# A change to a kernel

A Trainium2 kernel in Tile for eight cores. Each change is traced through the code before it is run; then its result is given, and at the end why.

## The inputs

From the reference program:

~~~python
D_MODEL = 1024
BATCH = 1
SEQ = 512
DEPTH = 1
HEAD_DIM = 64
N_HEADS_SB = 8
N_HEADS_FOX = 8
D_SB = N_HEADS_SB * HEAD_DIM
D_FOX = N_HEADS_FOX * HEAD_DIM
D_FF = 2816
CONV_WIDTH = 3
Q_BLOCK = 128
LN_EPS = 1e-5
DEEPNORM_ALPHA = (2.0 * DEPTH) ** 0.25
DEEPNORM_BETA = (8.0 * DEPTH) ** -0.25
FORGET_BIAS_MEAN = 3.0
SPLIT_SIZES = (D_SB, D_SB, D_SB, D_FOX, D_FOX, D_FOX, N_HEADS_FOX, D_MODEL, D_MODEL)
SPLIT_POINTS = tuple(int(v) for v in np.cumsum(SPLIT_SIZES)[:-1])
N_IN = int(sum(SPLIT_SIZES))
kernel_name = 'hybrid_stickbreak_fox_convglu_deepnorm'
_drawn_inputs = setup_float32
def setup_float32(seed: int = 0) -> dict:
    key = jax.random.key(0)
    ks = jax.random.split(key, 16)
    f32 = jnp.float32
    x = jax.random.normal(ks[0], (BATCH, SEQ, D_MODEL), f32)
    col_scale = np.ones((N_IN,), np.float32)
    bounds = (0,) + SPLIT_POINTS + (N_IN,)
    for idx in (2, 5):
        col_scale[bounds[idx]:bounds[idx + 1]] = DEEPNORM_BETA
    bias_offset = np.zeros((N_IN,), np.float32)
    bias_offset[bounds[6]:bounds[7]] = FORGET_BIAS_MEAN
    w_in = jax.random.normal(ks[1], (DEPTH, D_MODEL, N_IN), f32) * D_MODEL ** -0.5 * jnp.asarray(col_scale)
    b_in = 0.02 * jax.random.normal(ks[2], (DEPTH, N_IN), f32) + jnp.asarray(bias_offset)
    w_proj_sb = jax.random.normal(ks[3], (DEPTH, D_SB, D_MODEL), f32) * D_SB ** -0.5 * DEEPNORM_BETA
    w_proj_fox = jax.random.normal(ks[4], (DEPTH, D_FOX, D_MODEL), f32) * D_FOX ** -0.5 * DEEPNORM_BETA
    w_out = jax.random.normal(ks[5], (DEPTH, D_MODEL, D_MODEL), f32) * D_MODEL ** -0.5 * DEEPNORM_BETA
    ln1_g = 1.0 + 0.02 * jax.random.normal(ks[6], (DEPTH, D_MODEL), f32)
    ln1_b = 0.02 * jax.random.normal(ks[7], (DEPTH, D_MODEL), f32)
    w_up = jax.random.normal(ks[8], (DEPTH, D_MODEL, 2 * D_FF), f32) * D_MODEL ** -0.5
    w_conv = jax.random.normal(ks[9], (DEPTH, CONV_WIDTH, D_FF), f32) * CONV_WIDTH ** -0.5
    b_conv = 0.02 * jax.random.normal(ks[10], (DEPTH, D_FF), f32)
    w_down = jax.random.normal(ks[11], (DEPTH, D_FF, D_MODEL), f32) * D_FF ** -0.5 * DEEPNORM_BETA
    ln2_g = 1.0 + 0.02 * jax.random.normal(ks[12], (DEPTH, D_MODEL), f32)
    ln2_b = 0.02 * jax.random.normal(ks[13], (DEPTH, D_MODEL), f32)
    return {'x': x, 'w_in': w_in, 'b_in': b_in, 'w_proj_sb': w_proj_sb,
            'w_proj_fox': w_proj_fox, 'w_out': w_out, 'ln1_g': ln1_g, 'ln1_b': ln1_b,
            'w_up': w_up, 'w_conv': w_conv, 'b_conv': b_conv, 'w_down': w_down,
            'ln2_g': ln2_g, 'ln2_b': ln2_b}
def setup_float32(seed=0):
    import zlib
    import numpy as np
    out = dict(_drawn_inputs(seed))
    spreads = {}
    factors = {'ln1_b': 2.741, 'b_conv': 8.0, 'ln2_g': 2.892, 'ln2_b': 2.747}
    for name, (base, spread) in spreads.items():
        noise = np.random.default_rng([zlib.crc32(name.encode()), seed]).standard_normal(out[name].shape)
        drawn = base * np.exp(spread * noise) if base else spread * noise
        out[name] = __import__('jax').numpy.asarray(drawn.astype(out[name].dtype))
    for name, factor in factors.items():
        out[name] = (out[name] * factor).astype(out[name].dtype)
    return out
def setup_inputs():
    return {k: jnp.asarray(v).astype(jnp.bfloat16) for k, v in setup_float32(0).items()}
~~~

## The kernel

This version passes the check below.

~~~python
from concourse import mybir
import concourse.bass as bass
from concourse.libnrt import PhysicalAddress, get_dma_mask_from_physical, logical_to_physical_core_id
from contextlib import ExitStack
G8 = [list(range(8))]
ALPHA = 2.0 ** 0.25
EPS = 1e-5
NEG = -1e30
BF = mybir.dt.bfloat16
F32 = mybir.dt.float32
ACTF = mybir.ActivationFunctionType
ALU = mybir.AluOpType
ENG = mybir.EngineType
FW = [128, 128, 96]
CORES = ("core_a", "core_b", "hbm")
def input_shard_spec():
    return {"w_conv": (None, None, CORES), "b_conv": (None, CORES)}
def kernel(tc, ins, outs):
    nc = tc.nc
    x, out = ins["x"][0], outs[0][0]
    w_in, b_in = ins["w_in"][0], ins["b_in"]
    with (
        tc.sbuf_pool(name="sb", bufs=1) as sb,
        tc.psum_pool(name="ps", bufs=1) as pp,
        tc.manual_schedule(engines={ENG.PE, ENG.DVE, ENG.Activation, ENG.SP}),
        ExitStack() as ctx,
    ):
        def ps(bank, shape=(128, 512), dt=F32):
            return pp.tile(list(shape), dt, tag=f"b{bank}", name=f"ps{bank}")
        def wcols(p, base, n, mul):
            return w_in[:, bass.ds(p * mul + base, n)].rearrange("(t p) c -> p t c", p=128)
        xs = sb.tile([128, 4, 1024], BF, name="xs", tag="xs")
        pa = nc.scalar.partition_id()
        for c in range(3):
            nc.sync.dma_start(out=xs[:, c, :], in_=x[c * 128:(c + 1) * 128, :])
        pid = nc.sync.partition_id()
        rr = sb.tile([4, 128], BF, name="rr")
        bf = sb.tile([128, 1], BF, name="bf")
        bvb = sb.tile([128, 128], BF, name="bvb")
        wf = sb.tile([128, 8, 1], BF, name="wf")
        wqk = sb.tile([128, 8, 2, 2, 64], BF, name="wqk")
        wv = sb.tile([128, 8, 128], BF, name="wv")
        wg = sb.tile([128, 8, 256], BF, name="wg")
        def load_qk(eng, p, h):
            for qk in range(2):
                eng.dma_start(out=wqk[:, :, h, qk, :], in_=wcols(p, (h * 3 + qk) * 512, 64, 64))
        def load_bqk(h):
            nc.sync.dma_start(
                out=rr[h:h + 1, :].rearrange("o (i c) -> o i c", i=2),
                in_=b_in[0:1, 1536 * h:1536 * h + 1024].rearrange("o (i c) -> o i c", i=2)[:, :, bass.ds(pid * 64, 64)],
            )
        load_qk(nc.scalar, pa, 0)
        nc.sync.dma_start(out=xs[:, 3, :], in_=x[384:512, :])
        nc.sync.dma_start(out=wf[:], in_=wcols(pid, 3072, 1, 1))
        load_qk(nc.sync, pid, 1)
        load_bqk(0)
        load_bqk(1)
        nc.sync.dma_start(
            out=rr[2:4, :], in_=b_in[0:1, bass.ds(pid * 256 + 3080, 256)].rearrange("o (t c) -> (o t) c", t=2)
        )
        nc.sync.dma_start(out=bf[:], in_=b_in[0:1, bass.ds(pid + 3072, 1)].to_broadcast([128, 1]))
        for h in range(2):
            nc.sync.dma_start(
                out=bvb[:, 64 * h:64 * h + 64],
                in_=b_in[0:1, bass.ds(pid * 64 + 1024 + 1536 * h, 64)].to_broadcast([128, 64]),
            )
        for h in range(2):
            nc.sync.dma_start(out=wv[:, :, h * 64:(h + 1) * 64], in_=wcols(pid, (h * 3 + 2) * 512, 64, 64))
        nc.sync.dma_start(out=wg[:], in_=wcols(pid, 3080, 256, 256))
        wp = [sb.tile([128, 4, 1024], BF, name=f"wp{h}", tag=f"wp{h}") for h in range(2)]
        for h, nm in ((0, "w_proj_sb"), (1, "w_proj_fox")):
            nc.sync.dma_start(out=wp[h][:], in_=ins[nm][0].rearrange("(p t) n -> p t n", t=4))
        xr = sb.tile([128, 512], BF, name="xr")
        for h in range(2):
            nc.sync.dma_start(out=xr[64 * h:64 * h + 64, :], in_=x[bass.ds(pid * 64, 64), 512 * h:512 * h + 512])
        lnp = sb.tile([128, 2, 512], BF, name="lnp")
        lnw = sb.tile([8, 512], BF, name="lnw")
        lnr = sb.tile([16, 128], BF, name="lnr")
        cw = sb.tile([4, 352], BF, name="cw")
        def gate_on(d, dep):
            tc.add_manual_dep(
                d.ins, dep.ins.name, mybir.DependencyInfo(mybir.DependencyClass.Sync, mybir.DependencyReason.DATA),
                reason="bulk load behind an exchange",
            )
        wout = sb.tile([128, 2, 4, 1024], BF, name="wout")
        wup = sb.tile([128, 8, 2, 352], BF, name="wup")
        wd = sb.tile([128, 8, 3, 1024], BF, name="wd")
        wdv = ins["w_down"][0].rearrange("(r f) n -> f r n", r=8)
        wov = ins["w_out"][0].rearrange("(i a p) n -> a p i n", a=2, p=128)
        def load_wout(dep, a, i0, i1):
            d = nc.sync.dma_start(out=wout[:, a, i0:i1, :], in_=wov[a][:, i0:i1, :])
            if dep is not None:
                gate_on(d, dep)
        def load_wd(dep, j, hs):
            for h in hs:
                d = nc.sync.dma_start(
                    out=wd[0:FW[j], 2 * h:2 * h + 2, j, :], in_=wdv[j * 128:j * 128 + FW[j], 2 * h:2 * h + 2, :]
                )
                if dep is not None:
                    gate_on(d, dep)
        load_wout(None, 0, 0, 2)
        load_wout(None, 0, 2, 4)
        load_wout(None, 1, 0, 1)
        def const(name, dt, base_val, sel=None, eng=nc.gpsimd):
            t = sb.tile([128, 128], dt, name=name)
            eng.memset(t[:], base_val)
            if sel is not None:
                op, fill, step, mult = sel
                nc.gpsimd.affine_select(
                    out=t[:], in_=t[:], compare_op=op, fill=fill, base=0, pattern=[[step, 128]], channel_multiplier=mult
                )
            return t
        wz = sb.tile([128, 512], BF, name="wz")
        nc.vector.memset(wz[:], 0.0)
        ident = const("ident", BF, 0.0, (ALU.not_equal, 1.0, -1, 1), nc.vector)
        tri_neg = const("tri_neg", BF, -1.0, (ALU.is_ge, 0.0, -1, 1), nc.vector)
        neg1 = const("neg1", BF, -1.0, None, nc.vector)
        m_sb = const("m_sb", BF, 0.0, (ALU.is_gt, NEG, 1, -1), nc.vector)
        m_fq = const("m_fq", BF, 0.0, (ALU.is_ge, NEG, -1, 1), nc.vector)
        s32 = const("s32", BF, 1.0 / 32)
        ones = sb.tile([128, 512], BF, name="ones")
        nc.gpsimd.memset(ones[:], 1.0)
        zf = sb.tile([128, 512], F32, name="zf")
        nc.gpsimd.memset(zf[:], 0.0)
        pairm = const("pairm", F32, 0.0, (ALU.not_equal, 0.5, -1, 1))
        for b in (64, -64):
            nc.gpsimd.affine_select(
                out=pairm[:], in_=pairm[:], compare_op=ALU.not_equal, fill=0.5, base=b, pattern=[[-1, 128]],
                channel_multiplier=1,
            )
        sel = sb.tile([8, 4, 2, 64], BF, name="sel")
        nc.gpsimd.memset(sel[:], 0.0)
        nc.gpsimd.affine_select(
            out=sel[:], in_=sel[:], compare_op=ALU.not_equal, fill=1.0, base=0, pattern=[[-2, 4], [-1, 2], [0, 64]],
            channel_multiplier=1,
        )
        nc.gpsimd.dma_start(out=cw[0:3, :], in_=ins["w_conv"][0])
        nc.gpsimd.dma_start(out=cw[3:4, :], in_=ins["b_conv"][:, :])
        for i, nm in enumerate(("ln1_g", "ln1_b")):
            nc.gpsimd.dma_start(out=lnr[8 * i:8 * i + 8, :], in_=ins[nm].rearrange("a (m p) -> (a m) p", p=128))
        for i, nm in enumerate(("ln1_g", "ln1_b", "ln2_g", "ln2_b")):
            nc.gpsimd.dma_start(out=lnw[2 * i:2 * i + 2, :], in_=ins[nm].rearrange("a (h n) -> (a h) n", h=2))
        fat = sb.tile([128, 2, 8, 256], BF, name="fat")
        fa = [fat[:, h] for h in range(2)]
        nc.gpsimd.memset(fat[:], 0.0)
        eps = sb.tile([128, 1], F32, name="eps")
        nc.vector.memset(eps[:], EPS)
        eps4 = sb.tile([128, 1], F32, name="eps4")
        nc.vector.memset(eps4[:], 4.0 * EPS)
        dum = sb.tile([128, 8], F32, name="dum")
        def preload(func, col):
            nc.scalar.activation(dum[:, col:col + 1], eps[:], func)
        preload(ACTF.Softplus, 0)
        def warm(bank, n):
            w = ps(bank)
            for _ in range(n):
                nc.tensor.matmul(w[:], wz[:, 0:128], wz[:], start=True, stop=True)
        warm(7, 5)
        xT = sb.tile([128, 4, 8, 128], BF, name="xT")
        qkp = [[ps(5), ps(6)], None]
        qT = sb.tile([128, 512], BF, name="qT")
        kT = sb.tile([128, 512], BF, name="kT")
        def trans(c):
            for a in range(2):
                tp = ps(2 * (c % 2) + a, (128, 4, 128), BF)
                for k in range(4):
                    nc.tensor.transpose(tp[:, k, :], xs[:, c, (4 * a + k) * 128:(4 * a + k + 1) * 128], ident[:])
                (nc.scalar.copy if a == 0 else nc.vector.tensor_copy)(xT[:, c, 4 * a:4 * a + 4, :], tp[:])
        fq = ps(4)
        fhl = [sb.tile([128, 512], BF, name=f"fhl{i}") for i in range(2)]
        def forget_parts():
            for k in range(8):
                g = k % 4
                nc.tensor.matmul(
                    fq[32 * g:32 * g + 32, :], wf[:, k, :].to_broadcast([128, 32]), xT[:, :, k, :], start=(k < 4), stop=(k >= 4),
                    skip_group_check=True,
                )
        def forget_split():
            nc.scalar.copy(fhl[0][:], fq[:])
            nc.vector.tensor_tensor(fhl[1][:], fq[:], fhl[0][:], ALU.subtract)
        def qk_mm(h, ks, c=None):
            cs = slice(0, 512) if c is None else slice(128 * c, 128 * c + 128)
            for k in ks:
                for i in range(2):
                    nc.tensor.matmul(
                        qkp[h][i][64 * i:64 * i + 64, cs], wqk[:, k, h, i, :], xT[:, :, k, :] if c is None else xT[:, c, k, :],
                        start=(k == 0), stop=(k == 7),
                    )
        def qk_out(h):
            nc.vector.tensor_scalar(
                qT[64 * h:64 * h + 64, :], qkp[h][0][0:64, :], bc[0:64, h:h + 1], 0.125, ALU.add, ALU.mult
            )
            nc.scalar.activation(kT[64 * h:64 * h + 64, :], qkp[h][1][64:128, :], ACTF.Identity, bias=bc[64:128, h:h + 1])
        trans(0)
        trans(1)
        trans(2)
        warm(7, 2)
        qk_mm(0, range(8), 0)
        qk_mm(0, range(8), 1)
        trans(3)
        qk_mm(0, range(8), 2)
        bcp = ps(7, (128, 4), BF)
        nc.tensor.transpose(bcp[:], rr[:], ident[0:4, 0:4])
        bc = sb.tile([128, 4], F32, name="bc")
        nc.vector.tensor_copy(bc[:], bcp[:])
        nbf = sb.tile([128, 1], F32, name="nbf")
        nc.vector.tensor_scalar(nbf[:], bf[:], -1.0, None, ALU.mult)
        hb = sb.tile([128, 2], F32, name="hb")
        nc.vector.tensor_scalar(hb[:], bc[:, 2:4], 0.5, None, ALU.mult)
        qk_mm(0, range(8), 3)
        qk_out(0)
        qkp[1] = [ps(5), ps(6)]
        zsb = [ps(0), ps(1), ps(2, (128, 256))]
        spt = [sb.tile([128, w], BF, name=f"sp{i}") for i, w in enumerate((512, 512, 256))]
        pst = [sb.tile([128, w], BF, name=f"psb{i}") for i, w in enumerate((512, 512, 256))]
        LOC = [(0, 0), (1, 0), (2, 0), (1, 384)]
        FLOC = {3: (0, 0), 2: (1, 0), 1: (2, 0), 0: (1, 384)}
        def blk(ts, j, a=0, b=None):
            t, o = LOC[j]
            return ts[t][:, o + a:o + (512 - 128 * j if b is None else b)]
        def fblk(i, a=0):
            t, o = FLOC[i]
            return zqb[t][:, o + a:o + 128 * (i + 1)]
        for j in (0, 1, 2, 3):
            nc.tensor.matmul(blk(zsb, j, 0, 128), ident[:], m_sb[:], start=(j != 3), stop=False, skip_group_check=True)
        forget_parts()
        forget_split()
        for j in (0, 1, 3, 2):
            nc.tensor.matmul(
                blk(zsb, j), kT[0:64, 128 * j:128 * j + 128], qT[0:64, 128 * j:512], start=False, stop=True, skip_group_check=True
            )
        qk_mm(1, range(0, 2))
        fp_ = ps(3)
        for i in range(2):
            nc.tensor.matmul(fp_[:], s32[:], fhl[i][:], start=(i == 0), stop=(i == 1))
        for i in range(3):
            nc.scalar.activation(spt[i][:], zsb[i][:], ACTF.Softplus)
        lsp = sb.tile([128, 512], F32, name="lsp")
        nc.scalar.activation(lsp[:], fp_[:], ACTF.Softplus, scale=-1.0, bias=nbf[:])
        ncum = sb.tile([128, 512], F32, name="ncum")
        nc.vector.tensor_tensor_scan(ncum[:], lsp[:], zf[:], 0.0, ALU.add, ALU.add)
        qk_mm(1, range(2, 8))
        qk_out(1)
        preload(ACTF.Exp, 1)
        vp = [ps(b, (128, 2, 128)) for b in (5, 6)]
        vv = sb.tile([128, 4, 128], BF, name="vv")
        def v_mm(c):
            o = vp[c // 2][:, c % 2, :]
            for k in range(8):
                nc.tensor.matmul(o, xT[:, c, k, :], wv[:, k, :], start=(k == 0), stop=(k == 7))
        for j in range(4):
            nc.tensor.matmul(blk(zsb, j), tri_neg[:], blk(spt, j), start=False, stop=(j == 3), skip_group_check=True)
            for jj in range(j + 1, 4):
                nc.tensor.matmul(
                    blk(zsb, j, 128 * (jj - j)), neg1[:], blk(spt, jj), start=False, stop=(jj == 3), skip_group_check=True
                )
        zqb = [ps(4), ps(7), ps(3, (128, 256))]
        for i in (3, 2, 1, 0):
            nc.tensor.matmul(fblk(i, 128 * i), ident[:], m_fq[:], start=(i != 0), stop=False, skip_group_check=True)
        for i in (3, 2, 0, 1):
            nc.tensor.matmul(
                fblk(i), qT[64:128, 128 * i:128 * i + 128], kT[64:128, 0:128 * (i + 1)], start=False, stop=True,
                skip_group_check=True,
            )
        zc = sb.tile([128, 4, 512], F32, name="zc")
        nmx = sb.tile([128, 4], F32, name="nmx")
        den = sb.tile([128, 4], F32, name="den")
        rden = sb.tile([128, 4], F32, name="rden")
        pf = sb.tile([128, 4, 512], BF, name="pf")
        def fox_max(i):
            W = 128 * (i + 1)
            nc.vector.tensor_tensor_reduce(
                zc[:, i, 0:W], fblk(i), ncum[:, 0:W], -1.0, 3e38, ALU.add, ALU.min, accum_out=nmx[:, i:i + 1]
            )
            nc.scalar.activation(
                pf[:, i, 0:W], zc[:, i, 0:W], ACTF.Exp, scale=-1.0, bias=nmx[:, i:i + 1], accum_out=den[:, i:i + 1]
            )
        def fox_norm(i):
            W = 128 * (i + 1)
            nc.vector.reciprocal(rden[:, i:i + 1], den[:, i:i + 1])
            nc.vector.tensor_scalar(pf[:, i, 0:W], pf[:, i, 0:W], rden[:, i:i + 1], None, ALU.mult)
        for c in range(4):
            v_mm(c)
        for i in (3, 2, 1, 0):
            fox_max(i)
        for i in range(3):
            nc.scalar.activation(pst[i][:], zsb[i][:], ACTF.Exp)
        for i in (3, 2, 1, 0):
            fox_norm(i)
        def v_out(h):
            nc.vector.tensor_tensor(
                vv[:, 2 * h:2 * h + 2, :], vp[h][:], bvb[:].rearrange("p (o c) -> p o c", o=1).to_broadcast([128, 2, 128]), ALU.add
            )
        for h in range(2):
            v_out(h)
        ptt = sb.tile([128, 4, 512], BF, name="ptt")
        ptb = [ps(4, (128, 7, 128), BF), ps(3, (128, 3, 128), BF)]
        PT0 = {3: (0, 0), 2: (0, 4), 1: (1, 0), 0: (1, 2)}
        def fox_t(i):
            t, o = PT0[i]
            for j in range(i + 1):
                nc.tensor.transpose(ptb[t][:, o + j, :], pf[:, i, 128 * j:128 * j + 128], ident[:])
        def fox_tc(i, cp):
            t, o = PT0[i]
            return cp(ptt[:, 0:i + 1, 128 * i:128 * i + 128], ptb[t][:, o:o + i + 1, :])
        ob = [ps(5)]
        oT = sb.tile([128, 512], BF, name="oT")
        gs = [sb.tile([128, 512], BF, name=f"gs{g}") for g in range(2)]
        def gate_mm(g, z, ks):
            for k in ks:
                nc.tensor.matmul(z[:], wg[:, k, 128 * g:128 * g + 128], xT[:, :, k, :], start=(k == 0), stop=(k == 7))
        gz = [ps(7), ps(0)]
        gate_mm(0, gz[0], range(0, 4))
        fox_t(3)
        fox_t(2)
        gate_mm(0, gz[0], range(4, 6))
        fox_t(1)
        fox_t(0)
        gate_mm(0, gz[0], range(6, 8))
        fox_tc(3, nc.vector.tensor_copy)
        fox_tc(2, nc.scalar.copy)
        fox_tc(1, nc.vector.tensor_copy)
        fox_tc(0, nc.vector.tensor_copy)
        for j in (0, 1, 3, 2):
            nc.tensor.matmul(
                ob[0][0:64, 128 * j:512], vv[:, j, 0:64], blk(pst, j), start=(j == 0), stop=(j == 2), skip_group_check=True
            )
        nc.scalar.activation(gs[0][:], gz[0][:], ACTF.Tanh, scale=0.5, bias=hb[:, 0:1])
        osb = nc.scalar.copy(oT[0:64, :], ob[0][0:64, :])
        for a in (1, 0):
            b = ps((3, 6)[a], (128, 256))
            for i in (2 * a + 1, 2 * a):
                for j in range(i + 1):
                    nc.tensor.matmul(
                        b[64:128, 128 * (i % 2):128 * (i % 2) + 128], vv[:, j, 64:128], ptt[:, j, 128 * i:128 * i + 128],
                        start=(j == 0), stop=(j == i), skip_group_check=True,
                    )
            cp_ = nc.vector.tensor_copy if a else nc.scalar.copy
            ofx = cp_(oT[64:128, 256 * a:256 * a + 256], b[64:128, :])
        gate_mm(1, gz[1], range(0, 8))
        gev = nc.scalar.activation(gs[1][:], gz[1][:], ACTF.Tanh, scale=0.5, bias=hb[:, 1:2])
        oa = [sb.tile([128, 4, 64], BF, name=f"oa{h}") for h in range(2)]
        ga = [sb.tile([128, 8, 64], BF, name=f"ga{g}") for g in range(2)]
        xgt = sb.tile([128, 4, 8, 2, 64], BF, name="xgt", tag="xs")
        ag = [sb.tile([128, 8, 64], BF, name=f"ag{j}") for j in range(3)]
        col = tc.collective(
            replica_groups=G8,
            shared_outs=[oa[0][:], oa[1][:], ga[0][:], ga[1][:], xgt[:]] + [a[0:w] for a, w in zip(ag, FW)], sems=11,
        )
        cc = ctx.enter_context(col)
        def send(dst, src, sem, **pat):
            inc = cc.remote_dma_broadcast_einops(dst, src, remote_sem=cc.sems[sem], **pat)
            cc.wait_inc(cc.sems[sem], inc, acquire=[dst])
        def send_g(g):
            send(ga[g][:], gs[g][:], 2 + g, rearrange="R p (S f) -> S p R f", sizes=dict(S=8))
        send_g(0)
        for h in (1, 0):
            send(oa[h][:], oT[64 * h:64 * h + 64, :], h, rearrange="R (p t) (S f) -> S (R p) t f", sizes=dict(t=4, S=8))
        send_g(1)
        load_wout(osb, 1, 1, 3)
        load_wout(gev, 1, 3, 4)
        for g in range(2):
            d = nc.sync.dma_start(
                out=wup[:, :, g, :],
                in_=ins["w_up"][0][:, bass.ds(pid * 352 + g * 2816, 352)].rearrange("(t p) c -> p t c", p=128),
            )
            gate_on(d, gev)
        load_wd(None, 0, range(1))
        ar = sb.tile([128, 512], F32, name="ar")
        nc.vector.tensor_scalar(ar[:], xr[:], 2.0 * ALPHA, None, ALU.mult)
        def hi_lo(t, name):
            hl = [sb.tile([128, 512], BF, name=f"{name}{i}", tag=f"rhl{i}") for i in range(2)]
            nc.vector.tensor_copy(hl[0][:], t[:])
            nc.vector.tensor_tensor(hl[1][:], t[:], hl[0][:], ALU.subtract)
            return hl
        arl = hi_lo(ar, "ar")
        cp = ps(5, (128, 32), BF)
        for j in range(3):
            nc.tensor.transpose(cp[0:FW[j], 4 * j:4 * j + 4], cw[:, 128 * j:128 * j + FW[j]], ident[0:4, 0:4])
        nc.tensor.transpose(cp[:, 12:28], lnr[:], ident[0:16, 0:16])
        pc = sb.tile([128, 28], F32, name="pc")
        for j in range(3):
            nc.vector.tensor_copy(pc[0:FW[j], 4 * j:4 * j + 4], cp[0:FW[j], 4 * j:4 * j + 4])
        nc.vector.tensor_copy(pc[:, 12:28], cp[:, 12:28])
        preload(ACTF.Sqrt, 2)
        mgh = sb.tile([128, 512], BF, name="mgh")
        mgs = sb.tile([128, 512], BF, name="mgs")
        mg = [sb.tile([128, 4, 64], BF, name=f"mg{a}") for a in range(2)]
        yp = {(1, 0): ps(3, (128, 4, 64)), (1, 1): ps(4, (128, 4, 64)), (0, 0): ps(1, (128, 4, 64)), (0, 1): ps(2, (128, 4, 64))}
        def merge(h, a):
            hs = slice(256 * a, 256 * a + 256)
            nc.vector.scalar_tensor_tensor(
                (mgh if h else mgs)[:, hs], ga[a][:, 4 * h:4 * h + 4, :].rearrange("p r f -> p (r f)"), 1.0,
                yp[h, a][:].rearrange("p m s -> p (m s)"), ALU.add, ALU.mult,
            )
        for a in range(2):
            for h in (1, 0):
                for i in range(4):
                    c0 = (2 * i + a) * 128
                    for t in range(4):
                        nc.tensor.matmul(yp[h, a][:, i, :], wp[h][:, t, c0:c0 + 128], oa[h][:, t, :], start=(t == 0), stop=(t == 3))
                merge(h, a)
            nc.vector.tensor_tensor(
                mg[a][:].rearrange("p m s -> p (m s)"), mgs[:, 256 * a:256 * a + 256], mgh[:, 256 * a:256 * a + 256], ALU.add
            )
        lb = [ps(5), ps(6)]
        def ln_row(i, b):
            nc.tensor.matmul(b[:], sel[:, i].rearrange("r h s -> r (h s)"), lnw[:], start=True, stop=True)
        for i in range(2):
            ln_row(i, lb[i])
        COLS = ((0, 384), (384, 512))
        def residual(banks, hl):
            for b, (c0, c1) in zip(banks, COLS):
                for i in range(2):
                    nc.tensor.matmul(
                        b[:], ident[:], hl[i][:, c0:c1], start=(i == 0), stop=False, skip_group_check=True
                    )
        def pairs(b, cs, lhs, rhs, last):
            for h in range(2):
                nc.tensor.matmul(
                    b[64 * h:64 * h + 64, :], lhs, rhs[:, 512 * h + cs[0]:512 * h + cs[1]], start=False, stop=last, skip_group_check=True
                )
        mp = [ps(7, (128, 384)), ps(0, (128, 128))]
        residual(mp, arl)
        for a in range(2):
            for b, cs in zip(mp, COLS):
                for i in range(4):
                    pairs(b, cs, mg[a][:, i, :], wout[:, a, i, :], a == 1 and i == 3)
        def ln_stats(banks, name, fill, sbank, scale):
            st = sb.tile([128, 2, 6], F32, name=f"st{name}")
            mv = sb.tile([128, 2], F32, name=f"mv{name}")
            for i, b in enumerate(banks):
                nc.vector.bn_stats(st[:, i, :], b[:])
            nc.vector.bn_aggr(mv[:], st[:].rearrange("p a b -> p (a b)"))
            warm(4, fill[0])
            sp_ = ps(sbank, (128, 2))
            nc.tensor.matmul(sp_[:], pairm[:], mv[:], start=True, stop=True)
            warm(4, fill[1])
            ms = sb.tile([128, 6], F32, name=f"ms{name}")
            nc.vector.tensor_tensor(ms[:, 2:3], mv[:, 0:1], sp_[:, 0:1], ALU.subtract)
            nc.vector.tensor_copy(ms[:, 0:1], sp_[:, 0:1])
            nc.vector.scalar_tensor_tensor(ms[:, 1:2], ms[:, 2:3], ms[:, 2:3], sp_[:, 1:2], ALU.mult, ALU.add)
            nc.scalar.activation(ms[:, 3:4], ms[:, 1:2], ACTF.Sqrt, bias=scale[:])
            return ms
        xt1 = [sb.tile([128, 2, 64], BF, name=f"xt1{h}") for h in range(4)]
        ms1 = ln_stats(mp, "1", (4, 6), 3, eps4)
        u1 = sb.tile([128, 512], BF, name="u1")
        zc1 = sb.tile([128, 384], BF, name="zc1")
        nc.vector.tensor_scalar(zc1[:], mp[0][:], ms1[:, 0:1], None, ALU.subtract)
        nc.vector.reciprocal(ms1[:, 4:5], ms1[:, 3:4])
        for kk in range(4):
            cs = slice(128 * kk, 128 * kk + 128)
            if kk < 3:
                nc.vector.tensor_scalar(u1[:, cs], zc1[:, cs], ms1[:, 4:5], None, ALU.mult)
            else:
                nc.vector.tensor_scalar(u1[:, cs], mp[1][:], ms1[:, 0:1], ms1[:, 4:5], ALU.subtract, ALU.mult)
        for kk in range(4):
            cs = slice(128 * kk, 128 * kk + 128)
            if kk == 0:
                tps = [ps(b, (128, 64), BF)[:] for b in (1, 2)]
                for h in range(2):
                    hs = slice(64 * h, 64 * h + 64)
                    nc.tensor.transpose(tps[h], u1[hs, cs], ident[hs, hs])
            else:
                tp = ps((1, 4, 3, 1)[kk], (128, 2, 64), BF)
                nc.tensor.transpose(tp[:].rearrange("p h s -> p (h s)"), u1[:, cs], ident[:])
                tps = [tp[:, h, :] for h in range(2)]
            for h in range(2):
                k = 4 * h + kk
                gc, bc = pc[:, 12 + k:13 + k], pc[:, 20 + k:21 + k]
                if (kk == 0 and h == 1) or kk in (1, 3):
                    x1e = nc.scalar.activation(xt1[kk][:, h, :], tps[h], ACTF.Identity, scale=gc, bias=bc)
                else:
                    nc.vector.tensor_scalar(xt1[kk][:, h, :], tps[h], gc, bc, ALU.mult, ALU.add)
            send(
                xgt[:, kk].rearrange("p r h s -> p r (h s)"), xt1[kk][:].rearrange("p h s -> p (h s)"), 4 + kk,
                repeat="R p f -> S p R f",
            )
        preload(ACTF.Gelu, 3)
        lb += [ps(7), ps(4)]
        for i in (2, 3):
            ln_row(i, lb[i])
        warm(0, 4)
        x1 = sb.tile([128, 512], F32, name="x1")
        nc.vector.tensor_tensor(x1[:], u1[:], lb[0][:], ALU.mult)
        nc.vector.tensor_tensor(x1[:], x1[:], lb[1][:], ALU.add)
        for i in range(2):
            nc.scalar.copy(lnp[:, i, :], lb[2 + i][:])
        nc.vector.tensor_scalar(x1[:], x1[:], ALPHA, None, ALU.mult)
        xl = hi_lo(x1, "x1")
        load_wd(x1e, 0, range(1, 3))
        up = {}
        UB = {(0, 0): 0, (0, 1): 1, (0, 2): 2, (1, 0): 4, (1, 1): 5, (1, 2): 3}
        def up_mm(g, j, kks=range(4)):
            if (g, j) not in up:
                up[g, j] = ps(UB[g, j])
            mm = None
            for kk in kks:
                for h in range(2):
                    mm = nc.tensor.matmul(
                        up[g, j][0:FW[j], :], wup[:, 4 * h + kk, g, j * 128:j * 128 + FW[j]],
                        xgt[:, kk, :, h, :], start=(kk == 0 and h == 0), stop=(kk == 3 and h == 1),
                    )
            return mm
        cg = [sb.tile([128, 512], F32, name=f"cg{j}") for j in range(3)]
        hg = [sb.tile([128, 512], BF, name=f"hg{j}") for j in range(3)]
        aT = [sb.tile([128, 512], BF, name=f"aT{j}") for j in range(3)]
        def conv(j):
            w = FW[j]
            u, t = up[0, j], cg[j]
            tap = lambda i: pc[0:w, 4 * j + i:4 * j + i + 1]
            nc.scalar.activation(t[0:w, :], u[0:w, :], ACTF.Identity, scale=tap(2), bias=tap(3))
            nc.vector.scalar_tensor_tensor(t[0:w, 1:512], u[0:w, 0:511], tap(1), t[0:w, 1:512], ALU.mult, ALU.add)
            nc.vector.scalar_tensor_tensor(t[0:w, 2:512], u[0:w, 0:510], tap(0), t[0:w, 2:512], ALU.mult, ALU.add)
        for kk in range(3):
            for j in range(3):
                mm = up_mm(0, j, (kk,))
                if (kk, j) == (0, 2):
                    load_wd(mm, 0, range(3, 4))
                elif (kk, j) == (1, 2):
                    load_wd(mm, 1, range(0, 1))
                elif (kk, j) == (2, 2):
                    load_wd(mm, 1, range(1, 2))
        up_mm(0, 0, (3,))
        conv(0)
        up_mm(0, 1, (3,))
        conv(1)
        nc.scalar.activation(hg[0][:], cg[0][:], ACTF.Gelu)
        mm = up_mm(0, 2, (3,))
        load_wd(mm, 1, range(2, 3))
        def val(j):
            w = FW[j]
            mul = nc.vector.tensor_tensor(aT[j][0:w, :], up[1, j][0:w, :], hg[j][0:w, :], ALU.mult)
            send(ag[j][0:w], aT[j][0:w, :], 8 + j, rearrange="R p (S f) -> S p R f", sizes=dict(S=8))
            return mul
        mm = up_mm(1, 0, range(0, 2))
        load_wd(mm, 1, range(3, 4))
        up_mm(1, 0, range(2, 4))
        mul = val(0)
        load_wd(mul, 2, range(0, 1))
        conv(2)
        nc.scalar.activation(hg[1][:], cg[1][:], ACTF.Gelu)
        nc.scalar.activation(hg[2][0:96, :], cg[2][0:96, :], ACTF.Gelu)
        preload(ACTF.Sqrt, 4)
        mm = up_mm(1, 1)
        load_wd(mm, 2, range(1, 2))
        val(1)
        mm = up_mm(1, 2)
        load_wd(mm, 2, range(2, 3))
        mul = val(2)
        load_wd(mul, 2, range(3, 4))
        ctx.close()
        dp = [ps(6, (128, 384)), ps(7, (128, 128))]
        residual(dp, xl)
        for j in range(3):
            for b, cs in zip(dp, COLS):
                for r in range(8):
                    pairs(b, cs, ag[j][0:FW[j], r, :], wd[0:FW[j], r, j, :], j == 2 and r == 7)
        ov = out.rearrange("(r s) (h n) -> h s r n", r=8, h=2)
        ms2 = ln_stats(dp, "2", (0, 0), 0, eps)
        y2 = sb.tile([128, 512], BF, name="y2")
        z2 = sb.tile([128, 512], F32, name="z2")
        def scale_g(b, c0, c1, o):
            nc.vector.scalar_tensor_tensor(
                z2[:, c0:c1], b[:, c0 - o:c1 - o], ms2[:, 0:1], lnp[:, 0, c0:c1], ALU.subtract, ALU.mult
            )
        for c in range(2):
            s_ = slice(256 * c, 256 * c + 256)
            if c == 0:
                scale_g(dp[0], 0, 256, 0)
                nc.vector.reciprocal(ms2[:, 4:5], ms2[:, 3:4])
            else:
                scale_g(dp[0], 256, 384, 0)
                scale_g(dp[1], 384, 512, 384)
            nc.vector.scalar_tensor_tensor(y2[:, s_], z2[:, s_], ms2[:, 4:5], lnp[:, 1, s_], ALU.mult, ALU.add)
        def phys(core):
            return logical_to_physical_core_id(core, 0)
        with tc.collective(replica_groups=G8, shared_outs=fa, sems=2) as cc:
            for arm in tc.SwitchCoreId(engines=[ENG.Pool], n=128):
                r = arm.logical % 8
                chip = arm.logical - r
                dst = PhysicalAddress.from_phys(phys(chip))
                masks = [get_dma_mask_from_physical(phys(chip + k), phys(chip)) for k in range(8)]
                for c in range(2):
                    cc.remote_dma(
                        fa[c][:, r, :], y2[:, 256 * c:256 * c + 256], remote_sem=cc.sems[c], pid=dst.pnc,
                        routing_id=dst.rid, dma_engine_mask=masks[r],
                    )
                if r == 0:
                    for c in range(2):
                        cc.wait_inc(cc.sems[c], sum(m.bit_count() for m in masks), acquire=[fa[c]])
        for c in range(2):
            for h, eng in enumerate((nc.sync, nc.scalar)):
                for r0, r1 in ((0, 4), (4, 8)) if c == 0 and h == 0 else ((0, 8),):
                    eng.dma_start(
                        out=ov[h][:, r0:r1, 256 * c:256 * c + 256], in_=fa[c][64 * h:64 * h + 64, r0:r1]
                    )
~~~

## The check

Each version is built for the chip and then run in the instruction-level simulator with its race detector on. The run must end, and the outputs must be finite and agree with the reference within bounds. A version can fail by a data race, a semaphore race, a deadlock, NaN or inf, wrong values, a read of memory that it has not written, or a refusal by the build. The simulator fills memory that was never written with NaN and refuses most reads of bytes that still belong to an earlier tile. Tile gives a tile its slot at its first write; tiles of one tag take their slots in the order in which the code first writes them, while other ready work may be reordered; a deadlock over slots is found when the kernel is built.

## Change 1, to the kernel above

~~~diff
--- before.py
+++ after.py
@@ -44,17 +44,14 @@
         def load_qk(eng, p, h):
             for qk in range(2):
                 eng.dma_start(out=wqk[:, :, h, qk, :], in_=wcols(p, (h * 3 + qk) * 512, 64, 64))
-        def load_bqk(h):
-            nc.sync.dma_start(
-                out=rr[h:h + 1, :].rearrange("o (i c) -> o i c", i=2),
-                in_=b_in[0:1, 1536 * h:1536 * h + 1024].rearrange("o (i c) -> o i c", i=2)[:, :, bass.ds(pid * 64, 64)],
-            )
         load_qk(nc.scalar, pa, 0)
         nc.sync.dma_start(out=xs[:, 3, :], in_=x[384:512, :])
         nc.sync.dma_start(out=wf[:], in_=wcols(pid, 3072, 1, 1))
+        nc.sync.dma_start(
+            out=rr[0:2, :].rearrange("h (i c) -> h i c", i=2),
+            in_=b_in[0:1, 0:3072].rearrange("o (h i c) -> (o h) i c", h=2, i=3)[:, 0:2, bass.ds(pid * 64, 64)],
+        )
         load_qk(nc.sync, pid, 1)
-        load_bqk(0)
-        load_bqk(1)
         nc.sync.dma_start(
             out=rr[2:4, :], in_=b_in[0:1, bass.ds(pid * 256 + 3080, 256)].rearrange("o (t c) -> (o t) c", t=2)
         )
@@ -91,13 +88,10 @@
             d = nc.sync.dma_start(out=wout[:, a, i0:i1, :], in_=wov[a][:, i0:i1, :])
             if dep is not None:
                 gate_on(d, dep)
-        def load_wd(dep, j, hs):
-            for h in hs:
-                d = nc.sync.dma_start(
-                    out=wd[0:FW[j], 2 * h:2 * h + 2, j, :], in_=wdv[j * 128:j * 128 + FW[j], 2 * h:2 * h + 2, :]
-                )
-                if dep is not None:
-                    gate_on(d, dep)
+        def load_wd(dep, j, r0, r1):
+            d = nc.sync.dma_start(out=wd[0:FW[j], r0:r1, j, :], in_=wdv[j * 128:j * 128 + FW[j], r0:r1, :])
+            if dep is not None:
+                gate_on(d, dep)
         load_wout(None, 0, 0, 2)
         load_wout(None, 0, 2, 4)
         load_wout(None, 1, 0, 1)
@@ -128,6 +122,8 @@
                 out=pairm[:], in_=pairm[:], compare_op=ALU.not_equal, fill=0.5, base=b, pattern=[[-1, 128]],
                 channel_multiplier=1,
             )
+        stk = sb.tile([128, 64], BF, name="stk")
+        nc.vector.tensor_scalar(stk[:], pairm[:, 0:64], 2.0, None, ALU.mult)
         sel = sb.tile([8, 4, 2, 64], BF, name="sel")
         nc.gpsimd.memset(sel[:], 0.0)
         nc.gpsimd.affine_select(
@@ -365,15 +361,15 @@
                 in_=ins["w_up"][0][:, bass.ds(pid * 352 + g * 2816, 352)].rearrange("(t p) c -> p t c", p=128),
             )
             gate_on(d, gev)
-        load_wd(None, 0, range(1))
-        ar = sb.tile([128, 512], F32, name="ar")
-        nc.vector.tensor_scalar(ar[:], xr[:], 2.0 * ALPHA, None, ALU.mult)
-        def hi_lo(t, name):
-            hl = [sb.tile([128, 512], BF, name=f"{name}{i}", tag=f"rhl{i}") for i in range(2)]
-            nc.vector.tensor_copy(hl[0][:], t[:])
-            nc.vector.tensor_tensor(hl[1][:], t[:], hl[0][:], ALU.subtract)
+        load_wd(None, 0, 0, 2)
+        def hi_lo(t, scale, name):
+            hl = [sb.tile([128, 512], BF, name=f"{name}{h}", tag=f"rhl{h}") for h in range(2)]
+            for h in range(2):
+                p, q = slice(64 * h, 64 * h + 64), slice(64 - 64 * h, 128 - 64 * h)
+                nc.vector.tensor_scalar(hl[h][p, :], t[p, :], scale, None, ALU.mult)
+                nc.vector.scalar_tensor_tensor(hl[h][q, :], t[p, :], scale, hl[h][p, :], ALU.mult, ALU.subtract)
             return hl
-        arl = hi_lo(ar, "ar")
+        arl = hi_lo(xr, 2.0 * ALPHA, "ar")
         cp = ps(5, (128, 32), BF)
         for j in range(3):
             nc.tensor.transpose(cp[0:FW[j], 4 * j:4 * j + 4], cw[:, 128 * j:128 * j + FW[j]], ident[0:4, 0:4])
@@ -406,23 +402,22 @@
         lb = [ps(5), ps(6)]
         def ln_row(i, b):
             nc.tensor.matmul(b[:], sel[:, i].rearrange("r h s -> r (h s)"), lnw[:], start=True, stop=True)
-        for i in range(2):
-            ln_row(i, lb[i])
-        COLS = ((0, 384), (384, 512))
+        COLS = ((0, 256), (256, 512))
         def residual(banks, hl):
             for b, (c0, c1) in zip(banks, COLS):
-                for i in range(2):
+                for h in range(2):
                     nc.tensor.matmul(
-                        b[:], ident[:], hl[i][:, c0:c1], start=(i == 0), stop=False, skip_group_check=True
+                        b[64 * h:64 * h + 64, :], stk[:], hl[h][:, c0:c1], start=True, stop=False, skip_group_check=True
                     )
         def pairs(b, cs, lhs, rhs, last):
             for h in range(2):
                 nc.tensor.matmul(
                     b[64 * h:64 * h + 64, :], lhs, rhs[:, 512 * h + cs[0]:512 * h + cs[1]], start=False, stop=last, skip_group_check=True
                 )
-        mp = [ps(7, (128, 384)), ps(0, (128, 128))]
-        residual(mp, arl)
+        mp = [ps(7, (128, 256)), ps(0, (128, 256))]
         for a in range(2):
+            if a == 0:
+                residual(mp, arl)
             for b, cs in zip(mp, COLS):
                 for i in range(4):
                     pairs(b, cs, mg[a][:, i, :], wout[:, a, i, :], a == 1 and i == 3)
@@ -432,10 +427,10 @@
             for i, b in enumerate(banks):
                 nc.vector.bn_stats(st[:, i, :], b[:])
             nc.vector.bn_aggr(mv[:], st[:].rearrange("p a b -> p (a b)"))
-            warm(4, fill[0])
+            fill[0]()
             sp_ = ps(sbank, (128, 2))
             nc.tensor.matmul(sp_[:], pairm[:], mv[:], start=True, stop=True)
-            warm(4, fill[1])
+            fill[1]()
             ms = sb.tile([128, 6], F32, name=f"ms{name}")
             nc.vector.tensor_tensor(ms[:, 2:3], mv[:, 0:1], sp_[:, 0:1], ALU.subtract)
             nc.vector.tensor_copy(ms[:, 0:1], sp_[:, 0:1])
@@ -443,17 +438,21 @@
             nc.scalar.activation(ms[:, 3:4], ms[:, 1:2], ACTF.Sqrt, bias=scale[:])
             return ms
         xt1 = [sb.tile([128, 2, 64], BF, name=f"xt1{h}") for h in range(4)]
-        ms1 = ln_stats(mp, "1", (4, 6), 3, eps4)
+        def fill1():
+            for i in range(2):
+                ln_row(i, lb[i])
+            warm(4, 3)
+        ms1 = ln_stats(mp, "1", (lambda: warm(4, 2), fill1), 3, eps4)
         u1 = sb.tile([128, 512], BF, name="u1")
-        zc1 = sb.tile([128, 384], BF, name="zc1")
+        zc1 = sb.tile([128, 256], BF, name="zc1")
         nc.vector.tensor_scalar(zc1[:], mp[0][:], ms1[:, 0:1], None, ALU.subtract)
         nc.vector.reciprocal(ms1[:, 4:5], ms1[:, 3:4])
         for kk in range(4):
             cs = slice(128 * kk, 128 * kk + 128)
-            if kk < 3:
+            if kk < 2:
                 nc.vector.tensor_scalar(u1[:, cs], zc1[:, cs], ms1[:, 4:5], None, ALU.mult)
             else:
-                nc.vector.tensor_scalar(u1[:, cs], mp[1][:], ms1[:, 0:1], ms1[:, 4:5], ALU.subtract, ALU.mult)
+                nc.vector.tensor_scalar(u1[:, cs], mp[1][:, 128 * kk - 256:128 * kk - 128], ms1[:, 0:1], ms1[:, 4:5], ALU.subtract, ALU.mult)
         for kk in range(4):
             cs = slice(128 * kk, 128 * kk + 128)
             if kk == 0:
@@ -486,92 +485,106 @@
         nc.vector.tensor_tensor(x1[:], x1[:], lb[1][:], ALU.add)
         for i in range(2):
             nc.scalar.copy(lnp[:, i, :], lb[2 + i][:])
-        nc.vector.tensor_scalar(x1[:], x1[:], ALPHA, None, ALU.mult)
-        xl = hi_lo(x1, "x1")
-        load_wd(x1e, 0, range(1, 3))
-        up = {}
-        UB = {(0, 0): 0, (0, 1): 1, (0, 2): 2, (1, 0): 4, (1, 1): 5, (1, 2): 3}
-        def up_mm(g, j, kks=range(4)):
-            if (g, j) not in up:
-                up[g, j] = ps(UB[g, j])
+        xl = hi_lo(x1, ALPHA, "x1")
+        load_wd(x1e, 0, 2, 4)
+        load_wd(x1e, 0, 4, 6)
+        def up_mm(o, lhs, kks=range(4), split=False):
             mm = None
             for kk in kks:
                 for h in range(2):
-                    mm = nc.tensor.matmul(
-                        up[g, j][0:FW[j], :], wup[:, 4 * h + kk, g, j * 128:j * 128 + FW[j]],
-                        xgt[:, kk, :, h, :], start=(kk == 0 and h == 0), stop=(kk == 3 and h == 1),
-                    )
+                    if split:
+                        mm = nc.tensor.matmul(
+                            o[64 * h:64 * h + 64, :], lhs(4 * h + kk), xgt[:, kk, :, h, :], start=(kk == 0), stop=(kk == 3),
+                            skip_group_check=True,
+                        )
+                    else:
+                        mm = nc.tensor.matmul(
+                            o[:], lhs(4 * h + kk), xgt[:, kk, :, h, :], start=(kk == 0 and h == 0), stop=(kk == 3 and h == 1)
+                        )
             return mm
+        def cols(g, c0, c1):
+            return lambda k: wup[:, k, g, c0:c1]
         cg = [sb.tile([128, 512], F32, name=f"cg{j}") for j in range(3)]
         hg = [sb.tile([128, 512], BF, name=f"hg{j}") for j in range(3)]
         aT = [sb.tile([128, 512], BF, name=f"aT{j}") for j in range(3)]
-        def conv(j):
+        def conv(j, u):
             w = FW[j]
-            u, t = up[0, j], cg[j]
+            t = cg[j]
             tap = lambda i: pc[0:w, 4 * j + i:4 * j + i + 1]
             nc.scalar.activation(t[0:w, :], u[0:w, :], ACTF.Identity, scale=tap(2), bias=tap(3))
-            nc.vector.scalar_tensor_tensor(t[0:w, 1:512], u[0:w, 0:511], tap(1), t[0:w, 1:512], ALU.mult, ALU.add)
+            yield nc.vector.scalar_tensor_tensor(t[0:w, 1:512], u[0:w, 0:511], tap(1), t[0:w, 1:512], ALU.mult, ALU.add)
             nc.vector.scalar_tensor_tensor(t[0:w, 2:512], u[0:w, 0:510], tap(0), t[0:w, 2:512], ALU.mult, ALU.add)
-        for kk in range(3):
-            for j in range(3):
-                mm = up_mm(0, j, (kk,))
-                if (kk, j) == (0, 2):
-                    load_wd(mm, 0, range(3, 4))
-                elif (kk, j) == (1, 2):
-                    load_wd(mm, 1, range(0, 1))
-                elif (kk, j) == (2, 2):
-                    load_wd(mm, 1, range(1, 2))
-        up_mm(0, 0, (3,))
-        conv(0)
-        up_mm(0, 1, (3,))
-        conv(1)
-        nc.scalar.activation(hg[0][:], cg[0][:], ACTF.Gelu)
-        mm = up_mm(0, 2, (3,))
-        load_wd(mm, 1, range(2, 3))
-        def val(j):
+            yield nc.scalar.activation(hg[j][0:w, :], t[0:w, :], ACTF.Gelu)
+        def val(j, v):
             w = FW[j]
-            mul = nc.vector.tensor_tensor(aT[j][0:w, :], up[1, j][0:w, :], hg[j][0:w, :], ALU.mult)
+            mul = nc.vector.tensor_tensor(aT[j][0:w, :], v[0:w, :], hg[j][0:w, :], ALU.mult)
             send(ag[j][0:w], aT[j][0:w, :], 8 + j, rearrange="R p (S f) -> S p R f", sizes=dict(S=8))
             return mul
-        mm = up_mm(1, 0, range(0, 2))
-        load_wd(mm, 1, range(3, 4))
-        up_mm(1, 0, range(2, 4))
-        mul = val(0)
-        load_wd(mul, 2, range(0, 1))
-        conv(2)
-        nc.scalar.activation(hg[1][:], cg[1][:], ACTF.Gelu)
-        nc.scalar.activation(hg[2][0:96, :], cg[2][0:96, :], ACTF.Gelu)
+        gp = [ps(0), ps(1)]
+        vp_ = [ps(4), ps(5)]
+        for kk in range(4):
+            for j in range(2):
+                mm = up_mm(gp[j], cols(0, 128 * j, 128 * j + 128), (kk,))
+                if kk == 3:
+                    for _ in conv(j, gp[j]):
+                        pass
+            if kk == 2:
+                load_wd(mm, 0, 6, 8)
+        load_wd(mm, 1, 0, 2)
+        mm = up_mm(vp_[0], cols(1, 0, 128))
+        load_wd(mm, 1, 2, 4)
+        t6 = ps(3)
+        mm = up_mm(t6, cols(slice(0, 2), 320, 352), split=True)
+        load_wd(mm, 1, 4, 6)
+        t5 = ps(2)
+        mm = up_mm(t5, cols(slice(0, 2), 256, 320))
+        load_wd(mm, 1, 6, 8)
+        t6s = sb.tile([64, 512], F32, name="t6s")
+        u2 = sb.tile([96, 512], F32, name="u2")
+        v2 = sb.tile([96, 512], F32, name="v2")
+        val(0, vp_[0])
+        nc.scalar.copy(t6s[:], t6[64:128, :])
+        nc.vector.tensor_tensor(u2[64:96, :], t6[0:32, :], t6s[0:32, :], ALU.add)
+        nc.vector.tensor_tensor(v2[64:96, :], t6[32:64, :], t6s[32:64, :], ALU.add)
+        nc.scalar.copy(u2[0:64, :], t5[0:64, :])
+        c2 = conv(2, u2)
+        next(c2)
+        nc.scalar.copy(v2[0:64, :], t5[64:128, :])
+        up_mm(vp_[1], cols(1, 128, 256))
+        mul = val(1, vp_[1])
+        load_wd(mul, 2, 0, 2)
+        next(c2)
+        mul = val(2, v2)
         preload(ACTF.Sqrt, 4)
-        mm = up_mm(1, 1)
-        load_wd(mm, 2, range(1, 2))
-        val(1)
-        mm = up_mm(1, 2)
-        load_wd(mm, 2, range(2, 3))
-        mul = val(2)
-        load_wd(mul, 2, range(3, 4))
         ctx.close()
-        dp = [ps(6, (128, 384)), ps(7, (128, 128))]
+        dp = [ps(6, (128, 256)), ps(7, (128, 256))]
+        def down(j, rs):
+            for r in rs:
+                for b, cs in zip(dp, COLS):
+                    for h in range(2):
+                        mm = nc.tensor.matmul(
+                            b[64 * h:64 * h + 64, :], ag[j][0:FW[j], r, :], wd[0:FW[j], r, j, 512 * h + cs[0]:512 * h + cs[1]],
+                            start=False, stop=(j == 2 and r == 7), skip_group_check=True,
+                        )
+            return mm
         residual(dp, xl)
-        for j in range(3):
-            for b, cs in zip(dp, COLS):
-                for r in range(8):
-                    pairs(b, cs, ag[j][0:FW[j], r, :], wd[0:FW[j], r, j, :], j == 2 and r == 7)
+        mm = down(0, range(0, 2))
+        load_wd(mm, 2, 2, 4)
+        mm = down(0, range(2, 5))
+        load_wd(mm, 2, 4, 6)
+        mm = down(0, range(5, 8))
+        load_wd(mm, 2, 6, 8)
+        down(1, range(8))
+        down(2, range(8))
         ov = out.rearrange("(r s) (h n) -> h s r n", r=8, h=2)
-        ms2 = ln_stats(dp, "2", (0, 0), 0, eps)
+        ms2 = ln_stats(dp, "2", (lambda: None, lambda: None), 0, eps)
         y2 = sb.tile([128, 512], BF, name="y2")
         z2 = sb.tile([128, 512], F32, name="z2")
-        def scale_g(b, c0, c1, o):
-            nc.vector.scalar_tensor_tensor(
-                z2[:, c0:c1], b[:, c0 - o:c1 - o], ms2[:, 0:1], lnp[:, 0, c0:c1], ALU.subtract, ALU.mult
-            )
         for c in range(2):
             s_ = slice(256 * c, 256 * c + 256)
+            nc.vector.scalar_tensor_tensor(z2[:, s_], dp[c][:], ms2[:, 0:1], lnp[:, 0, s_], ALU.subtract, ALU.mult)
             if c == 0:
-                scale_g(dp[0], 0, 256, 0)
                 nc.vector.reciprocal(ms2[:, 4:5], ms2[:, 3:4])
-            else:
-                scale_g(dp[0], 256, 384, 0)
-                scale_g(dp[1], 384, 512, 384)
             nc.vector.scalar_tensor_tensor(y2[:, s_], z2[:, s_], ms2[:, 4:5], lnp[:, 1, s_], ALU.mult, ALU.add)
         def phys(core):
             return logical_to_physical_core_id(core, 0)
~~~

### Trace

1. Hunks in order.
 - rr bias load: two DMAs become one, into `rr[0:2, :]`.
 - `load_wd` takes `r0, r1`.
 - New `stk` [128,64] BF, made from `pairm`.
 - `hi_lo` takes a scale and splits by partition half; `ar` is gone (tags rhl0, rhl1).
 - `COLS` becomes 256/256; `residual` uses `stk`; `mp` is on banks 7 and 0.
 - `ln_row` for banks 5 and 6 moves into `fill1`; the `fill` entries become callables.
 - `zc1` shrinks and the u1 slices change.
 - The up phase is rewritten: `gp` on banks 0, 1; `vp_` on 4, 5; `t6` on 3; `t5` on 2; new `t6s`, `u2`, `v2`; `conv` is a generator.
 - `down` on `dp` banks 6 and 7, with gated loads inside; the output scaling is simplified.

2. rr load. `b_in[0:1, 0:3072]` split with h=2, i=3 gives c=512. Element (h,i,c) sits at 1536h+512i+64·pid+c, with i in 0..1. The old form had base 1536h and i stride 512, so the bytes are the same. For h=1, i=1, pid=7 the range is 2496..2559, inside 3072. Rows 2:4 keep their own DMA, so all four rows are written before the transpose into `bcp`. Closed.

3. `stk`. `pairm` is 0.5 where p-m is 0, 64 or -64. Columns 0:64 times 2.0 give 1 where p mod 64 = m. The DVE read follows the three Pool selects through the tile dependency. Can DVE waiting on Pool close a cycle? The Pool work that builds `pairm` needs only its own memset, and the earlier selects need DVE memsets issued before `stk`. No cycle.

4. `hi_lo`. For h=0, p=0:64 and q=64:128: `hl[0][0:64]` = bf16(scale·t[0:64]) and `hl[0][64:128]` = scale·t[0:64] − hi. For h=1 the halves swap: hi in rows 64:128, lo in rows 0:64. The two SBUF inputs of the `scalar_tensor_tensor` both start at partition p, so the Trainium skill's rule on Vector inputs starting in different quadrants is met; only the output is at q. `stk.T @ hl[h]` sums row m and row m+64, giving hi+lo of half h, written to `b[64*h:64*h+64]`. Scales 2·ALPHA on `xr` and ALPHA on unscaled `x1` match the removed multiplications. `x1` is not read later, so losing its in-place scaling costs nothing.

5. Accumulation flags in `residual`. Would the start of h=1 clear h=0's bits? The Trainium skill on PSUM says first_mm clears the bank only over the quadrants written: h=0 writes quadrants 0 and 1, h=1 writes 2 and 3. The `pairs` that follow use start=False on the same 256 columns, whose bits are set. Each half ends with stop at a=1, i=3. Nothing is lost.

6. rhl reuse. The second `hi_lo` waits for the residual(mp) matmuls, which sit earlier on PE and wait on nothing from the x1 writes. No slot cycle.

7. Slots around `fill1`. Bank 4 runs yp(1,1), warm(4,2), warm(4,3), tp kk=1, lb[3], then vp_[0]. Bank 5 runs cp, lb[0], vp_[1]. Bank 6 runs the fox b, lb[1], dp[0]. Each predecessor's readers are issued before the successor's first write: `pc` copies for cp, the x1 ops for lb[0] and lb[1], the `lnp` copy for lb[3]. `sp_` on bank 3 is written before `fill1`, so DVE statistics do not wait on it. Closed.

8. Slices. kk=0,1 read `zc1` columns 0:256. kk=2 reads `mp[1][:, 0:128]`, kk=3 reads `mp[1][:, 128:256]`. All 512 columns of u1 are produced. bn_stats now sees two equal banks.

9. Up phase, `gp`. kk=0: banks 0 and 1, start at h=0; kk=3 stops at h=1 and `conv(j)` is drained: Identity, tap 1, tap 0, Gelu. Bank 0's previous tile is warm(0,4), bank 1's is the kk=3 transpose, already read into xt1[3]. Closed.

10. `t6`. `wup[:, k, 0:2, 320:352]` is [128,2,32], M=64: rows 0:32 gate, 32:64 value. Half h goes to partitions 64h, with start at kk=0 for each h on disjoint quadrants. `t6s` takes partitions 64:128, so t6s[0:32] is the gate's h=1 part and t6s[32:64] the value's. `u2[64:96]` = t6[0:32]+t6s[0:32]; `v2[64:96]` = t6[32:64]+t6s[32:64]. Those are columns 320..351, rows 64..95 of chunk 2. Each add has one PSUM input, which VectorE allows, and starts of 0, 32 and 64 with 32 rows.

11. `t5`. Columns 256:320 of both halves give M=128: 0:64 gate to u2[0:64], 64:128 value to v2[0:64]. All 96 rows of both tiles are written before the Identity and `val(2, v2)`. Is a stationary operand with two free dims legal? Dim 0 steps one row, and later dims step along the partition (352, 1), a form the Trainium skill's operand encoding holds. Whether the builder takes it for weights the printed lines do not settle; this remains a residual risk.

12. `conv(2)` order. The first `next` issues Identity and tap 1; the second issues tap 0 and Gelu into hg[2][0:96]; `val(2)` comes after. ACT waits for DVE's u2 rows, and DVE before that waits on hg[0], whose Gelu is earlier on ACT. No cycle. ACT on t6 and the DVE adds share bank 3, but the adds need `t6s`, so the read precedes them.

13. `wd` coverage. j=0: 0-2, 2-4, 4-6, 6-8. j=1: the same four. j=2: 0-2 after val(1), then 2-4, 4-6, 6-8 gated on `down(0)` pieces. Those pieces precede `down(2)` on PE, need only j=0 slices, and SP has nothing ahead gated on later work. No hang. `down` with r=0, 3, 7 covers both banks and halves; stop comes at j=2, r=7. dp banks 6 and 7 are free once lb[1] and lb[2] are read.

14. SBUF, in bytes per partition, padded to 32. Old:
 - loads (xs through wd) 117248
 - constants through dum 15456
 - xT through ncum 21600
 - vv through gs 20576
 - oa, ga, ag 6144
 - ar, rhl, pc, mgh, mgs, mg 7296
 - ln tiles, xt1, u1, zc1, x1 5120
 - cg, hg, aT 12288
 - y2, z2 3072

 The total is 208800. The change adds stk 128 and t6s, u2, v2 6144; it removes ar 2048 and 256 of zc1, net +3968, so 212768. The Trainium skill gives about 208 KiB usable, that is 212992. It fits, with a narrow margin.

15. Output scaling. c=0 uses dp[0] with lnp columns 0:256, c=1 dp[1] with 256:512; the reciprocal lies between z2 and y2 of c=0, ahead of both uses. Correct.

16. Weighing. No order, value or slot fault was found. The riskiest new access is the split `t6`/`t5` regrouping, closed by the `u2`/`v2` row mapping. What remains is the narrow SBUF margin and the two-dim stationary operand, both build questions. The forecast is a pass.

Verdict before the run: it passes the check (chance of passing: 77 in 100).

### Result

The version was refused by the build.

~~~text
AssertionError: matmul: the stationary operand (lhsT) lowers to [[5632, 128], [352, 2], [1, 32]], which must be a [K, M] pattern with exactly one free dimension (got 3 dims including the partition dim); slice or rearrange lhsT so its free dims merge (the compiler back end: "RHS AP can only have one free dimension")
~~~

## Trying a fix

Step 11 left the two-dim stationary operand open. The message's `[5632, 128], [352, 2], [1, 32]` is `wup[:, k, 0:2, 320:352]`: row 8·2·352, then g and column, which cannot merge. The `t5` slice `256:320` has the same fault. `wup` must store each group's gate and value columns side by side.

~~~diff
--- before.py
+++ after.py
@@ -81,5 +81,5 @@
             )
         wout = sb.tile([128, 2, 4, 1024], BF, name="wout")
-        wup = sb.tile([128, 8, 2, 352], BF, name="wup")
+        wup = sb.tile([128, 8, 704], BF, name="wup")
         wd = sb.tile([128, 8, 3, 1024], BF, name="wd")
         wdv = ins["w_down"][0].rearrange("(r f) n -> f r n", r=8)
@@ -356,8 +356,8 @@
         load_wout(osb, 1, 1, 3)
         load_wout(gev, 1, 3, 4)
-        for g in range(2):
+        for o, c0, n in ((0, 0, 320), (320, 3072, 96), (416, 320, 32), (448, 2816, 256)):
             d = nc.sync.dma_start(
-                out=wup[:, :, g, :],
-                in_=ins["w_up"][0][:, bass.ds(pid * 352 + g * 2816, 352)].rearrange("(t p) c -> p t c", p=128),
+                out=wup[:, :, o:o + n],
+                in_=ins["w_up"][0][:, bass.ds(pid * 352 + c0, n)].rearrange("(t p) c -> p t c", p=128),
             )
             gate_on(d, gev)
@@ -503,6 +503,6 @@
                         )
             return mm
-        def cols(g, c0, c1):
-            return lambda k: wup[:, k, g, c0:c1]
+        def cols(c0, c1):
+            return lambda k: wup[:, k, c0:c1]
         cg = [sb.tile([128, 512], F32, name=f"cg{j}") for j in range(3)]
         hg = [sb.tile([128, 512], BF, name=f"hg{j}") for j in range(3)]
@@ -525,5 +525,5 @@
         for kk in range(4):
             for j in range(2):
-                mm = up_mm(gp[j], cols(0, 128 * j, 128 * j + 128), (kk,))
+                mm = up_mm(gp[j], cols(128 * j, 128 * j + 128), (kk,))
                 if kk == 3:
                     for _ in conv(j, gp[j]):
@@ -532,11 +532,11 @@
                 load_wd(mm, 0, 6, 8)
         load_wd(mm, 1, 0, 2)
-        mm = up_mm(vp_[0], cols(1, 0, 128))
+        mm = up_mm(vp_[0], cols(448, 576))
         load_wd(mm, 1, 2, 4)
         t6 = ps(3)
-        mm = up_mm(t6, cols(slice(0, 2), 320, 352), split=True)
+        mm = up_mm(t6, cols(384, 448), split=True)
         load_wd(mm, 1, 4, 6)
         t5 = ps(2)
-        mm = up_mm(t5, cols(slice(0, 2), 256, 320))
+        mm = up_mm(t5, cols(256, 384))
         load_wd(mm, 1, 6, 8)
         t6s = sb.tile([64, 512], F32, name="t6s")
@@ -545,11 +545,11 @@
         val(0, vp_[0])
         nc.scalar.copy(t6s[:], t6[64:128, :])
-        nc.vector.tensor_tensor(u2[64:96, :], t6[0:32, :], t6s[0:32, :], ALU.add)
-        nc.vector.tensor_tensor(v2[64:96, :], t6[32:64, :], t6s[32:64, :], ALU.add)
+        nc.vector.tensor_tensor(u2[64:96, :], t6[32:64, :], t6s[32:64, :], ALU.add)
+        nc.vector.tensor_tensor(v2[64:96, :], t6[0:32, :], t6s[0:32, :], ALU.add)
         nc.scalar.copy(u2[0:64, :], t5[0:64, :])
         c2 = conv(2, u2)
         next(c2)
         nc.scalar.copy(v2[0:64, :], t5[64:128, :])
-        up_mm(vp_[1], cols(1, 128, 256))
+        up_mm(vp_[1], cols(576, 704))
         mul = val(1, vp_[1])
         load_wd(mul, 2, 0, 2)
~~~

The layout gate 0:320, value 256:352, gate 320:352, value 0:256 fills 704 columns. `t5` reads 256:384, gate then value; `t6` reads 384:448, value then gate, so its two adds swap rows. Every weight slice has one free dimension. Four gated loads replace two, and `wup` keeps 11264 bytes. The narrow SBUF margin and faults behind the assertion remain the risk; a pass is likelier. Chance of passing: 80 in 100.

The patched version passed the check.

The run confirms the one-free-dimension cure and that the four loads fill `wup` consistently with its readers; it was not run on a chip. The patch cures the fault and keeps both regrouped matmuls. It gives up two large loads for four, with 32-column runs in one. Packing the columns by an on-chip copy is another place to mend, but a new tile under a tag of its own for the 192 columns of `t5` and `t6` takes 3072 bytes per partition, and step 14 leaves only a narrow margin.

## Why change 1 failed

In a matmul without DoubleRow, such as this one, the builder takes the stationary operand only as a [K, M] pattern with exactly one free dimension; the rule comes from the message. It binds after merging: two free dimensions pass if the outer step equals the inner run's length.

Before change 1 these lines were protected by a fixed `g` in `wup[:, 4 * h + kk, g, j * 128:j * 128 + FW[j]]`, which left one run of neighbouring columns per weight slice.

On a chip. The build refuses this version, so no program exists and nothing reaches a chip.

The trace in hindsight. Step 11 reached the place and left it open. It asked "Is a stationary operand with two free dims legal?" and leaned on the general operand encoding of the Trainium skill's SBUF page; the builder's limit on a matmul's stationary operand is narrower. The step wrote down the steps (352, 1) but did not ask whether the two dimensions merge. Step 16 named the risk again as a build question, yet called the `t6`/`t5` regrouping closed by the row mapping, which says nothing about the form of the operand, and forecast a pass.

The printed code gave a hint: the stationary operands of the passing kernel have one free dimension or merge to one. `sel[:, i].rearrange("r h s -> r (h s)")` writes the merge out, which suggests a required shape without proving it. In the matmuls, a pattern such as `xT[:, :, k, :]`, whose free dimensions do not merge, appears only as the moving operand.

Step 14's SBUF margin did not cause this refusal. The patched version keeps the size of `wup` and passed, so the tiles do fit; the run does not prove the exact total.

To carry over. When a change gives a matmul without DoubleRow a new stationary slice, lower it to steps and counts: if the free dimensions do not merge into one, as with a step of 352 over runs of 32, the build refuses it, even though a general operand encoding has room for more dimensions.
